# A change to a kernel

A Trainium2 kernel in Tile. Each change is traced through the code before it is run; then its result is given, and at the end why.

## The inputs

From the reference program:

~~~python
D_MODEL = 1024
BATCH = 1
SEQ = 2048
DEPTH = 2
N_MIXERS = 4
CONV_WIDTH = 3
CONV_DIM = D_MODEL
DIL_WINDOWS = (128, 512, 2048)
DIL_RATES = (1, 4, 16)
DIL_HEADS = 8
DIL_HEAD_DIM = D_MODEL // DIL_HEADS
DIL_DIM = DIL_HEADS * DIL_HEAD_DIM
SWA_HALF = 128
SWA_Q_HEADS = 16
SWA_KV_HEADS = 4
SWA_HEAD_DIM = 64
SWA_DIM = SWA_Q_HEADS * SWA_HEAD_DIM
DIFF_HEADS = 8
DIFF_HEAD_DIM = D_MODEL // (2 * DIFF_HEADS)
DIFF_DIM = DIFF_HEADS * 2 * DIFF_HEAD_DIM
Q_BLOCK = 128
ROPE_THETA = 10000.0
NORM_EPS = 1e-6
SUBLN_EPS = 1e-5
NEG_INF = -1e30
kernel_name = "hybrid_interleaved_bidir_encoder"
_drawn_inputs = setup_inputs
def setup_inputs(seed: int = 0) -> dict:
    key = jax.random.key(seed)
    ks = iter(jax.random.split(key, 32))
    nrm = lambda shape, s: jax.random.normal(next(ks), shape, jnp.float32) * s
    D = D_MODEL
    nA, nB, nC, nD = (_layers_of_type(t) for t in range(N_MIXERS))
    G = len(DIL_RATES)
    swa_in = 2 * SWA_DIM + 2 * SWA_KV_HEADS * SWA_HEAD_DIM
    return dict(
        x=nrm((BATCH, SEQ, D), 1.0),
        c=nrm((BATCH, D), 1.0),
        norm_g=1.0 + nrm((DEPTH, D), 0.02),
        w_mod=nrm((DEPTH, D, 3 * D), 0.5 * D ** -0.5),
        b_mod=nrm((DEPTH, 3 * D), 0.02),
        conv_w_in=nrm((nA, D, 4 * CONV_DIM), D ** -0.5),
        conv_k=nrm((nA, CONV_WIDTH, CONV_DIM), CONV_WIDTH ** -0.5),
        conv_w_out=nrm((nA, CONV_DIM, D), CONV_DIM ** -0.5),
        dil_w_in=nrm((nB, D, (2 * G + 2) * DIL_DIM), D ** -0.5),
        dil_w_out=nrm((nB, DIL_DIM, D), DIL_DIM ** -0.5),
        swa_w_in=nrm((nC, D, swa_in), D ** -0.5),
        swa_sink=nrm((nC, SWA_Q_HEADS), 1.0),
        swa_w_out=nrm((nC, SWA_DIM, D), SWA_DIM ** -0.5),
        diff_w_in=nrm((nD, D, 4 * DIFF_DIM), D ** -0.5),
        diff_lambda=nrm((nD, 4, DIFF_HEAD_DIM), 0.1),
        diff_subln_g=1.0 + nrm((nD, 2 * DIFF_HEAD_DIM), 0.02),
        diff_w_out=nrm((nD, DIFF_DIM, D), DIFF_DIM ** -0.5),
        final_g=1.0 + nrm((D,), 0.02),
    )
def setup_inputs(seed=0):
    import zlib
    import numpy as np
    out = dict(_drawn_inputs(seed))
    spreads = {}
    factors = {'norm_g': 5.216, 'final_g': 2.87}
    for name, (base, spread) in spreads.items():
        noise = np.random.default_rng([zlib.crc32(name.encode()), seed]).standard_normal(out[name].shape)
        drawn = base * np.exp(spread * noise) if base else spread * noise
        out[name] = __import__('jax').numpy.asarray(drawn.astype(out[name].dtype))
    for name, factor in factors.items():
        out[name] = (out[name] * factor).astype(out[name].dtype)
    return out
~~~

## The kernel

This version passes the check below.

~~~python
import itertools
import concourse.bass as bass
import concourse.tile as tile
from concourse import mybir
from concourse.masks import make_identity
F32 = mybir.dt.float32
F32R = mybir.dt.float32r
AF = mybir.ActivationFunctionType
ALU = mybir.AluOpType
AX = mybir.AxisListType
PSUM = bass.MemoryType.PSUM
DRAM = bass.MemoryType.DRAM
P = 128
S = 2048
D = 1024
KT = D // P
CH = 512
NCH = S // CH
NH = 8
NG = 3
RATES = (1, 4, 16)
EPS = 1e-6
SCALE = 128.0 ** -0.5
C_C, C_G, C_FG, C_B, C_K, C_END = 0, 8, 24, 32, 80, 104
def build(tc, nc, a):
    V, SC, G, PE, SY = nc.vector, nc.scalar, nc.gpsimd, nc.tensor, nc.sync
    const = tc.alloc_tile_pool(name="const", bufs=1)
    dram = tc.alloc_tile_pool(name="dram", bufs=1, space=DRAM)
    x1_d = [dram.tile([P, KT, CH], F32, name=f"x1_d{c}") for c in range(NCH)]
    q_d = [[dram.tile([P, S], F32, name=f"q_d{h}_{g}") for g in range(NG)] for h in range(NH)]
    k_d = [[dram.tile([P, S], F32, name=f"k_d{h}_{g}") for g in range(NG)] for h in range(NH)]
    z_d = [dram.tile([P, S], F32, name=f"z_d{h}") for h in range(NH)]
    v_d = [dram.tile([S, P], F32, name=f"v_d{h}") for h in range(NH)]
    y_d = [dram.tile([P, S], F32, name=f"y_d{h}") for h in range(NH)]
    st_d = [dram.tile([NG, 2 * S], F32, name=f"st_d{h}") for h in range(NH)]
    al_d = [dram.tile([NG, S], F32, name=f"al_d{h}") for h in range(NH)]
    sm = const.tile([P, C_END], F32, name="sm")
    SY.dma_start(out=sm, in_=a["small"])
    ident = const.tile([P, P], F32, name="ident")
    make_identity(nc, ident)
    ones = const.tile([P, P], F32, name="ones")
    V.memset(ones, 1.0)
    sc = const.tile([P, KT], F32, name="sc")
    SC.activation(out=sc, in_=sm[:, C_C:C_C + KT], func=AF.Silu)
    mod = const.tile([P, 48], F32, name="mod")
    amul = const.tile([P, 2 * KT], F32, name="amul")
    tl = const.tile([P, KT], F32, name="tl")
    small = const.tile([P, 8], F32, name="small")
    ps_mm = tc.alloc_tile_pool(name="ps_mm", bufs=7, space=PSUM)
    ps_s = tc.alloc_tile_pool(name="ps_s", bufs=1, space=PSUM)
    def mod_cols(pool, layer, j0, bufs, kb, on_pe=False, slots=None):
        n = 4 * P
        ps = ps_mm.tile([P, CH], F32, name="mm")
        acc = pool.tile([P, n], F32, name="macc", bufs=1)
        row = ps_s.tile([P, CH], F32, name="ss") if on_pe else None
        for k0 in range(0, KT, kb):
            w = next(slots) if slots else pool.tile([P, kb, n], F32, name="mw", bufs=bufs)
            SY.dma_start(out=w, in_=a["w_mod"][layer, k0 * P:(k0 + kb) * P, j0 * P:j0 * P + n]
                         .rearrange("(k p) n -> p k n", p=P))
            for i in range(kb):
                kt = k0 + i
                if on_pe:
                    PE.matmul(row[0:1, :], sc[:, kt:kt + 1], w[:, i, :], start=kt == 0, stop=kt == KT - 1)
                elif kt == 0:
                    V.tensor_scalar(out=acc, in0=w[:, i, :], scalar1=sc[:, 0:1], scalar2=None, op0=ALU.mult)
                else:
                    V.scalar_tensor_tensor(out=acc, in0=w[:, i, :], scalar=sc[:, kt:kt + 1], in1=acc,
                                           op0=ALU.mult, op1=ALU.add)
        col = layer * 24 + j0
        if on_pe:
            SC.copy(out=acc[0:1, :], in_=row[0:1, :])
            for j in range(4):
                PE.transpose(out=ps[:, j:j + 1], in_=acc[0:1, j * P:(j + 1) * P], identity=ident[0:1, 0:1])
            V.tensor_tensor(out=mod[:, col:col + 4], in0=ps[:, 0:4],
                            in1=sm[:, C_B + col:C_B + col + 4], op=ALU.add)
        else:
            for j in range(4):
                PE.transpose(out=ps[:, j * P:(j + 1) * P], in_=acc[:, j * P:(j + 1) * P], identity=ident)
            V.tensor_reduce(out=mod[:, col:col + 4], in_=ps.rearrange("p (j k) -> p j k", k=P),
                            op=ALU.add, axis=AX.X)
            V.tensor_tensor(out=mod[:, col:col + 4], in0=mod[:, col:col + 4],
                            in1=sm[:, C_B + col:C_B + col + 4], op=ALU.add)
        if 8 <= j0 < 16:
            o = layer * KT + j0 - 8
            V.scalar_tensor_tensor(out=amul[:, o:o + 4], in0=mod[:, col:col + 4], scalar=1.0,
                                   in1=sm[:, C_G + o:C_G + o + 4], op0=ALU.add, op1=ALU.mult)
    def load_w(w, raws, src, j0=0, eng=None):
        n = 1024 // src.shape[-1]
        for k0 in range(0, KT, n):
            raw = raws.tile([P, n, src.shape[-1]], F32, name="wraw", bufs=2)
            sl = slice(k0, k0 + n)
            cl = slice(j0, j0 + src.shape[-1])
            SY.dma_start(out=raw, in_=src[:, sl, :])
            SC.copy(out=w[:, 0, sl, cl], in_=raw)
            (eng or G).tensor_tensor(out=w[:, 1, sl, cl], in0=raw, in1=w[:, 0, sl, cl].bitcast(F32), op=ALU.subtract)
    def load_pair(wpool, s0, s1=None, eng=None):
        w = wpool.tile([P, 2, KT, 2 * P], F32R, name="w", bufs=2)
        load_w(w, wpool, s0)
        if s1 is not None:
            load_w(w, wpool, s1, P, eng)
        return w
    def gemm(ps, lhs, rhs, kts=range(KT), start=True, stop=True):
        n = len(kts)
        for i, kt in enumerate(kts):
            for j, (l, r) in enumerate(((0, 0), (0, 1), (1, 0))):
                PE.matmul(ps, lhs(l, kt), rhs(r, kt), start=start and i == 0 and j == 0,
                          stop=stop and i == n - 1 and j == 2)
    def w_of(w, j=0):
        return lambda l, kt: w[:, l, kt, j * P:(j + 1) * P]
    def h_of(slot, lo=0, n=None):
        hi = lo + (n or slot.shape[-1])
        return lambda r, kt: slot[:, r, kt, lo:hi]
    def split(hi, lo, src):
        SC.copy(out=hi, in_=src)
        V.tensor_tensor(out=lo, in0=src, in1=hi.bitcast(F32), op=ALU.subtract)
    def rstd_row(ps, var, r):
        V.tensor_scalar(out=var, in0=ps, scalar1=1.0 / D, scalar2=EPS, op0=ALU.mult, op1=ALU.add)
        SC.activation(out=r, in_=var, func=AF.Sqrt)
        V.reciprocal(out=r, in_=r)
        V.scalar_tensor_tensor(out=var, in0=var, scalar=-0.5, in1=r, op0=ALU.mult, op1=ALU.mult)
        V.tensor_tensor(out=var, in0=var, in1=r, op=ALU.mult)
        V.scalar_tensor_tensor(out=r, in0=var, scalar=1.5, in1=r, op0=ALU.add, op1=ALU.mult)
        return r
    def rstd_cols(sqs, new, r):
        n = r.shape[-1]
        nb = -(-n // P)
        m = n // nb
        ss = ps_s.tile([P, CH], F32, name="ss")
        for j in range(nb):
            for i, sq in enumerate(sqs):
                PE.matmul(ss[0:m, j:j + 1], sq[:, j * m:(j + 1) * m], ones[:, 0:1],
                          start=i == 0, stop=i == len(sqs) - 1)
        diag = new()
        var, rt = small[0:m, 0:nb], small[0:m, 4:4 + nb]
        V.tensor_scalar(out=var, in0=ss[0:m, 0:nb], scalar1=1.0 / D, scalar2=EPS, op0=ALU.mult, op1=ALU.add)
        SC.activation(out=rt, in_=var, func=AF.Sqrt)
        V.reciprocal(out=rt, in_=rt)
        V.scalar_tensor_tensor(out=var, in0=var, scalar=-0.5, in1=rt, op0=ALU.mult, op1=ALU.mult)
        V.tensor_tensor(out=var, in0=var, in1=rt, op=ALU.mult)
        V.scalar_tensor_tensor(out=rt, in0=var, scalar=1.5, in1=rt, op0=ALU.add, op1=ALU.mult)
        bc = ps_s.tile([P, CH], F32, name="ss")
        for j in range(nb):
            d = diag[0:m, j * m:(j + 1) * m]
            if j % 2:
                SC.activation(out=d, in_=ident[0:m, 0:m], func=AF.Copy, scale=rt[:, j:j + 1])
            else:
                V.tensor_scalar(out=d, in0=ident[0:m, 0:m], scalar1=rt[:, j:j + 1], scalar2=None, op0=ALU.mult)
            PE.matmul(bc[:, j * m:(j + 1) * m], ones[0:m, :], d, start=True, stop=True)
        SC.copy(out=r, in_=bc[:, 0:n])
        return r
    class SumSq:
        def __init__(self, pool, n, name="acc", bufs=1, row=True, new=None, acc=None, eng=None):
            self.pool, self.n, self.row = pool, n, row
            self.new = new or (lambda tag: pool.tile([P, CH], F32, name=tag, bufs=1)[:, 0:n])
            self.acc = acc if acc is not None else pool.tile([P, CH], F32, name=name, bufs=bufs)[:, 0:n]
            self.tags = ("sq", "var") if new is None else ("cg", "cv")
            self.count, self.eng = 0, eng or V
        def add(self, x):
            self.count += 1
            if self.count == 1:
                SC.activation(out=self.acc, in_=x, func=AF.Square)
                return
            self.sq = self.new(self.tags[0])
            SC.activation(out=self.sq, in_=x, func=AF.Square)
            if self.row or self.count < KT:
                self.eng.tensor_tensor(out=self.acc, in0=self.acc, in1=self.sq, op=ALU.add)
        def rstd(self, out=None, rpool=None, rname="rstd"):
            if out is None:
                out = (rpool or self.pool).tile([P, CH], F32, name=rname, bufs=1)[:, 0:self.n]
            if self.row:
                ps = ps_s.tile([P, CH], F32, name="ss")[:, 0:self.n]
                PE.matmul(ps, ones, self.acc, start=True, stop=True)
                return rstd_row(ps, self.new(self.tags[1]), out)
            return rstd_cols([self.acc, self.sq], lambda: self.new(self.tags[1]), out)
    def modulate(slot, xs, r, layer, kts=range(KT)):
        for kt in kts:
            x = xs(kt) if callable(xs) else xs[kt]
            o = layer * KT + kt
            am = amul[:, o:o + 1]
            sh = mod[:, layer * 24 + kt:layer * 24 + kt + 1]
            hi, lo = slot[:, 0, kt, :], slot[:, 1, kt, :]
            if kt % 2 == 0:
                V.scalar_tensor_tensor(out=x, in0=x, scalar=am, in1=r, op0=ALU.mult, op1=ALU.mult)
                SC.activation(out=hi, in_=x, func=AF.Identity, bias=sh)
                V.scalar_tensor_tensor(out=lo, in0=x, scalar=sh, in1=hi.bitcast(F32), op0=ALU.add, op1=ALU.subtract)
            else:
                G.tensor_tensor(out=x, in0=x, in1=r, op=ALU.mult)
                V.tensor_scalar(out=x, in0=x, scalar1=am, scalar2=sh, op0=ALU.mult, op1=ALU.add)
                SC.copy(out=hi, in_=x)
                G.tensor_tensor(out=lo, in0=x, in1=hi.bitcast(F32), op=ALU.subtract)
    def load_x1(pool, src, bufs):
        x = pool.tile([P, CH], F32, name="xk", bufs=bufs)[:, 0:src.shape[-1]]
        SY.dma_start(out=x, in_=src)
        return x
    def load_xs(pool, src, o, n, bufs):
        return [load_x1(pool, src[:, kt, o:o + n], bufs) for kt in range(KT)]
    def norm(pool, slot, xs, layer):
        n = slot.shape[-1]
        s = SumSq(pool, n)
        for x in xs:
            s.add(x)
        modulate(slot, xs, s.rstd(), layer)
    wp = tc.alloc_tile_pool(name="wp", bufs=2, side="right")
    hp = tc.alloc_tile_pool(name="hA", bufs=1, side="right")
    yp = tc.alloc_tile_pool(name="yp", bufs=2)
    def y_tile():
        return yp.tile([P, 2, KT, CH], F32R, name="y")
    rp = tc.alloc_tile_pool(name="rp", bufs=1)
    NA = 342
    hA = [hp.tile([P, 2, KT, NA], F32R, name="hA0")]
    xslots = iter([t[:, q, 0:NA] for t in [yp.tile([P, 16, CH], F32, name="y") for i in range(2)] for q in range(16)])
    stages = [hp.tile([P, 2, KT, NA], F32, name=f"hA{i}").rearrange("p l k n -> p (l k n)") for i in (2, 1)]
    wslots = itertools.cycle([st[:, i * 1024:(i + 1) * 1024].rearrange("p (k n) -> p k n", k=2)
                              for st in stages for i in range(5)])
    rA, xA = {}, {}
    def start_x(i):
        xA[i] = [next(xslots) for kt in range(KT)]
        for kt, x in enumerate(xA[i]):
            SY.dma_start(out=x, in_=a["x"][:, kt, i * NA:(i + 1) * NA])
    acc = []
    def prep(lp, i):
        def new(tag):
            return lp.tile([P, NA], F32, name=tag)
        if i:
            sq = SumSq(lp, NA, new=new, acc=acc[0])
            for x in xA[i]:
                sq.add(x)
            rA[i] = sq.rstd(next(xslots))
            hA.append(hp.tile([P, 2, KT, NA], F32R, name=f"hA{i}"))
            modulate(hA[i], xA[i], rA[i], 0)
            return
        start_x(0)
        mod_cols(lp, 0, 0, 2, 2, False, wslots)
        sq = SumSq(lp, NA, row=False, new=new, acc=next(xslots), eng=G)
        for x in xA[0]:
            sq.add(x)
        rA[0] = sq.rstd(next(xslots))
        mod_cols(lp, 0, 8, 2, 2, False, wslots)
        w = load_pair(wp, a["w0"][0], a["w0"][1])
        modulate(hA[0], xA[0], rA[0], 0, range(KT // 2))
        mod_cols(lp, 0, 12, 2, 2, True, wslots)
        mod_cols(lp, 0, 4, 2, 2, False, wslots)
        modulate(hA[0], xA[0], rA[0], 0, range(KT // 2, KT))
        start_x(1)
        acc.append(next(xslots))
        wz = load_pair(wp, a["w0"][2], a["w0"][3])
        start_x(2)
        return w, wz
    bgs = iter([(0, 16), (0, 20), (1, 0), (1, 4), (1, 8), (1, 12), (1, 16), (1, 20)])
    def in_proj(half, hs, ys):
        lp = tc.alloc_tile_pool(name=f"l0{half}", bufs=2)
        n_in = [NA] * 3 if half == 0 else [CH] * 2
        offs = [sum(n_in[:i]) for i in range(len(n_in))]
        tot, nt = sum(n_in), max(n_in)
        def conv_in(t, w, i):
            o, n = offs[i], n_in[i]
            pc = ps_mm.tile([P, CH], F32, name="mm")[:, 0:n]
            gemm(pc, w_of(w, 0), h_of(hs[i]))
            px = ps_mm.tile([P, CH], F32, name="mm")[:, 0:n]
            gemm(px, w_of(w, 1), h_of(hs[i]))
            cg = lp.tile([P, nt], F32, name="cg")[:, 0:n]
            SC.copy(out=cg, in_=pc)
            V.tensor_tensor(out=t[:, 1 + o:1 + o + n], in0=px, in1=cg, op=ALU.mult)
        def gates(w, i):
            n = min(n_in[i], S // 2 - offs[i])
            pz = ps_mm.tile([P, CH], F32, name="mm")[:, 0:n]
            gemm(pz, w_of(w, 0), h_of(hs[i], 0, n))
            pb = ps_mm.tile([P, CH], F32, name="mm")[:, 0:n]
            gemm(pb, w_of(w, 1), h_of(hs[i], 0, n))
            u = lp.tile([P, nt], F32, name="u", bufs=len(n_in))[:, 0:n]
            SC.activation(out=u, in_=pz, func=AF.Silu)
            V.tensor_tensor(out=u, in0=pb, in1=u, op=ALU.mult)
            return u
        def conv_out(e, t, u, i):
            o, n = offs[i], u.shape[-1]
            cv = lp.tile([P, nt], F32, name="cv")[:, 0:n]
            kc = [sm[:, C_K + q * KT + e:C_K + q * KT + e + 1] for q in range(3)]
            SC.activation(out=cv, in_=t[:, o:o + n], func=AF.Copy, scale=kc[0])
            V.scalar_tensor_tensor(out=cv, in0=t[:, o + 1:o + 1 + n], scalar=kc[1], in1=cv,
                                   op0=ALU.mult, op1=ALU.add)
            V.scalar_tensor_tensor(out=cv, in0=t[:, o + 2:o + 2 + n], scalar=kc[2], in1=cv,
                                   op0=ALU.mult, op1=ALU.add)
            V.tensor_tensor(out=cv, in0=cv, in1=u, op=ALU.mult)
            for c in range(2):
                lo, hi = max(o, c * CH), min(o + n, (c + 1) * CH)
                if lo < hi:
                    sl = slice(lo - c * CH, hi - c * CH)
                    split(ys[c][:, 0, e, sl], ys[c][:, 1, e, sl], cv[:, lo - o:hi - o])
        for e in range(KT):
            t = lp.tile([P, 1028], F32, name="t")
            if half or e:
                w = load_pair(wp, a["w0"][4 * e], a["w0"][4 * e + 1])
            if half == 0:
                V.memset(t[:, 0:1], 0.0)
            else:
                V.tensor_copy(out=t[:, 0:1], in_=tl[:, e:e + 1])
                V.memset(t[:, tot + 1:tot + 2], 0.0)
            if half == 0 and e == 0:
                w, wz = prep(lp, 0)
                us = []
                for i in range(len(n_in)):
                    if i < 2:
                        prep(lp, i + 1)
                    conv_in(t, w, i)
                    us.append(gates(wz, i))
                ys += [y_tile(), y_tile()]
                for i in range(len(n_in)):
                    conv_out(e, t, us[i], i)
            else:
                for i in range(len(n_in)):
                    conv_in(t, w, i)
                w = load_pair(wp, a["w0"][4 * e + 2], a["w0"][4 * e + 3])
                for i in range(len(n_in)):
                    conv_out(e, t, gates(w, i), i)
            if half == 0:
                V.tensor_copy(out=tl[:, e:e + 1], in_=t[:, S // 2:S // 2 + 1])
            if e % 2:
                mod_cols(lp, *next(bgs), 2, 1)
        lp.release()
    ys = []
    in_proj(0, hA, ys)
    hp.release()
    def wo0(pd):
        return load_pair(wp, a["wo0"][2 * pd], a["wo0"][2 * pd + 1], V)
    hp = tc.alloc_tile_pool(name="hB", bufs=2, side="right")
    op = tc.alloc_tile_pool(name="oA", bufs=1)
    hB = []
    ss = [SumSq(op, CH, f"acc{c}") for c in range(2)]
    for pd in range(KT // 2):
        w = wo0(pd)
        for c in range(2):
            for j in range(2):
                d = 2 * pd + j
                x = op.tile([P, CH], F32, name="xo", bufs=2)
                SY.dma_start(out=x, in_=a["x"][:, d, c * CH:(c + 1) * CH])
                ps = ps_mm.tile([P, CH], F32, name="mm")
                gemm(ps, w_of(w, j), h_of(ys[c]))
                V.scalar_tensor_tensor(out=x, in0=ps, scalar=mod[:, 16 + d:17 + d], in1=x,
                                       op0=ALU.mult, op1=ALU.add)
                SY.dma_start(out=x1_d[c][:, d, :], in_=x)
                ss[c].add(x)
        if pd < 2:
            s = hp.tile([P, 2, KT, CH], F32R, name="hB")
            norm(op, s, load_xs(op, a["x"], (pd + 2) * CH, CH, 9), 0)
            hB.append(s)
    r01 = [ss[c].rstd(None, rp, f"r{c}") for c in range(2)]
    op.release()
    ys = [y_tile(), y_tile()]
    in_proj(1, hB, ys)
    hp.release()
    hp = tc.alloc_tile_pool(name="hC", bufs=2, side="right")
    op = tc.alloc_tile_pool(name="oB", bufs=1)
    h1 = {}
    XB = 12
    w = None
    for c in (2, 3):
        xs = load_xs(op, a["x"], c * CH, CH, XB)
        ss = SumSq(op, CH, bufs=2)
        pds = range(KT // 2) if c == 2 else range(KT // 2 - 1, -1, -1)
        keep = {} if c == 2 else keep
        for i, pd in enumerate(pds):
            w = keep.pop(pd) if pd in keep else wo0(pd)
            if c == 2 and pd >= KT // 2 - 2:
                keep[pd] = w
            for j in range(2):
                d = 2 * pd + j
                ps = ps_mm.tile([P, CH], F32, name="mm")
                gemm(ps, w_of(w, j), h_of(ys[c - 2]))
                V.scalar_tensor_tensor(out=xs[d], in0=ps, scalar=mod[:, 16 + d:17 + d], in1=xs[d],
                                       op0=ALU.mult, op1=ALU.add)
                SY.dma_start(out=x1_d[c][:, d, :], in_=xs[d])
                ss.add(xs[d])
            if c == 2 and i in (0, 2):
                cc = i // 2
                h1[cc] = hp.tile([P, 2, KT, CH], F32R, name="hC")
                modulate(h1[cc], lambda kt: load_x1(op, x1_d[cc][:, kt, :], XB), r01[cc], 1)
        r = ss.rstd()
        h1[c] = y_tile()
        modulate(h1[c], xs, r, 1)
    def z_part(w, pr, cs):
        for c in cs:
            for j in range(2):
                ps = ps_mm.tile([P, CH], F32, name="mm")
                gemm(ps, w_of(w, j), h_of(h1[c]))
                zs = op.tile([P, CH], F32, name="xk", bufs=XB)
                SC.activation(out=zs, in_=ps, func=AF.Silu)
                SY.dma_start(out=z_d[2 * pr + j][:, c * CH:(c + 1) * CH], in_=zs)
    wz = [load_pair(wp, a["wz"][0], a["wz"][1]), load_pair(wp, a["wz"][2], a["wz"][3])]
    z_part(wz[0], 0, (0, 1, 2))
    z_part(wz[1], 1, (0, 1, 2))
    z_part(wz[0], 0, (3,))
    z_part(wz[1], 1, (3,))
    for pr in (2, 3):
        z_part(load_pair(wp, a["wz"][2 * pr], a["wz"][2 * pr + 1]), pr, range(NCH))
    op.release()
    rp.release()
    ps_s.release()
    ps_mm.release()
    ps_mm = tc.alloc_tile_pool(name="ps_mm1", bufs=5, space=PSUM)
    ps_q = tc.alloc_tile_pool(name="ps_q", bufs=3, space=PSUM, side="right")
    l1 = tc.alloc_tile_pool(name="l1", bufs=1, side="right")
    cos = l1.tile([P, S], F32, name="cos")
    sin = l1.tile([P, S], F32, name="sin")
    SY.dma_start(out=cos, in_=a["cos"])
    SY.dma_start(out=sin, in_=a["sin"])
    l1v = tc.alloc_tile_pool(name="l1v", bufs=1, side="right")
    for p in range(NCH):
        w = load_pair(wp, a["wv"][p])
        for c in range(NCH):
            vt = l1v.tile([P, 4, 2 * P], F32, name="vt", bufs=2)
            for tb in range(0, 4, 2):
                ps = ps_mm.tile([P, CH], F32, name="mm")
                for j in range(2):
                    gemm(ps[:, j * 2 * P:(j + 1) * 2 * P], h_of(h1[c], (tb + j) * P, P),
                         lambda l, kt: w[:, l, kt, :])
                SC.copy(out=vt[:, tb:tb + 2, :].rearrange("p t n -> p (t n)"), in_=ps)
            for j in range(2):
                SY.dma_start(out=v_d[2 * p + j][c * CH:(c + 1) * CH, :].rearrange("(t q) e -> q t e", q=P),
                             in_=vt[:, :, j * P:(j + 1) * P])
    l1v.release()
    l1r = tc.alloc_tile_pool(name="l1r", bufs=2, side="right")
    LAG = 38
    UN = 24
    EARLY = 14
    HP = 400
    def qk_chunk(w, Rs, r, c):
        n = CH // r
        cs = slice(c * CH, (c + 1) * CH)
        for j in range(2):
            ps = ps_mm.tile([P, CH], F32, name="mm")
            gemm(ps, w_of(w, j), h_of(h1[c]))
            sw = l1r.tile([P, CH], F32, name="sw", bufs=1)
            SC.copy(out=sw[0:64], in_=ps[64:128])
            SC.copy(out=sw[64:128], in_=ps[0:64])
            m1 = l1r.tile([P, CH], F32, name="m1", bufs=1)
            V.tensor_tensor(out=m1, in0=ps, in1=cos[:, cs], op=ALU.mult)
            G.tensor_tensor(out=sw, in0=sw, in1=sin[:, cs], op=ALU.mult)
            V.tensor_tensor(out=Rs[j].rearrange("p (r j) -> p j r", r=r)[:, c * n:(c + 1) * n, :],
                            in0=m1.rearrange("p (j r) -> p j r", r=r),
                            in1=sw.rearrange("p (j r) -> p j r", r=r), op=ALU.add)
    def qk_store(Rs, hd, g):
        SY.dma_start(out=q_d[hd][g], in_=Rs[0])
        SY.dma_start(out=k_d[hd][g], in_=Rs[1])
    for hd in range(NH):
        for g in range(NG):
            u = (hd * NG + g) * 2
            w = load_pair(wp, a["wqk"][u], a["wqk"][u + 1])
            Rs = [l1r.tile([P, S], F32, name=f"R{j}", bufs=1) for j in range(2)]
            cs = (3, 2, 0, 1)
            if (hd, g) == (NH - 1, NG - 1):
                cs = (3, 2)
            for c in cs:
                qk_chunk(w, Rs, RATES[g], c)
            if len(cs) == NCH:
                qk_store(Rs, hd, g)
    yp.release()
    mk = tc.alloc_tile_pool(name="mk", bufs=1)
    qkp = tc.alloc_tile_pool(name="qkp", bufs=2)
    prA = tc.alloc_tile_pool(name="prA", bufs=EARLY)
    mask = mk.tile([P, 3 * P], F32, name="mask")
    SY.dma_start(out=mask, in_=a["mask"])
    NB = (16, 4, 1)
    stats, qk, prs, als, vts, zts, Os, po_now, aqs, pts = {}, {}, {}, {}, {}, {}, {}, {}, {}, {}
    def block(g, b):
        res, i = divmod(b, NB[g])
        base = res * (S // RATES[g])
        if g == 2:
            return base, base, [(P, b)], mask[:, 2 * P:3 * P]
        first, last = i == 0, i == NB[g] - 1
        vi = i if g == 0 else 4 * i + res
        parts = [(64 if first else P, vi), (64 if last else P, vi + (1 if g == 0 else 4))]
        return base + i * P, base + max(0, i * P - 64), parts, mask[:, 64 if first else 0:192 if last else 256]
    def dma(**kw):
        return tc.keep_in_program_order(SY.dma_start(**kw))
    def load_qk(hd, g, u):
        if u == 0:
            qk[hd, g] = [qkp.tile([P, S], F32, name=n) for n in ("q", "k")]
            dma(out=qk[hd, g][0], in_=q_d[hd][g])
            dma(out=qk[hd, g][1], in_=k_d[hd][g])
    def pass1(hd, g, u):
        if u == 0 and g == 0:
            stats[hd] = mk.tile([P, NG, 32], F32, name="stat", bufs=2)
        q, k = qk[hd, g]
        stat = stats[hd]
        pq = ps_q.tile([P, 2, 2 * P], F32, name="pq")
        i = (24 * hd + 8 * g + u) % (LAG + 1)
        pr = (prA if i < EARLY else prB).tile([P, 2, 2 * P], F32, name="pr", bufs=EARLY if i < EARLY else LAG + 1 - EARLY)
        prs[hd, g, u] = pr
        for j in range(2):
            b = 2 * u + j
            q0, k0, parts, mask_ap = block(g, b)
            n = sum(m for m, _ in parts)
            cm, cl = (b, 16 + b) if g == 0 else (b // 4 * 8 + b % 4, b // 4 * 8 + 4 + b % 4) if g == 1 else (2 * b, 2 * b + 1)
            m_ap, l_ap = stat[:, g, cm:cm + 1], stat[:, g, cl:cl + 1]
            PE.matmul(pq[:, j, 0:n], q[:, q0:q0 + P], k[:, k0:k0 + n], start=True, stop=True)
            V.tensor_tensor_reduce(out=pr[:, j, 0:n], in0=pq[:, j, 0:n], in1=mask_ap,
                                   scale=-SCALE, scalar=3.0e38, op0=ALU.add, op1=ALU.min, accum_out=m_ap)
            SC.activation(out=pr[:, j, 0:n], in_=pr[:, j, 0:n], func=AF.Exp, scale=-1.0, bias=m_ap, accum_out=l_ap)
    def exchange_a(hd):
        stat = stats.pop(hd)
        pst = ps_t.tile([P, 4, P], F32, name="pt").rearrange("p a q -> p (a q)")
        PE.transpose(out=pst[0:96, 0:P], in_=stat.rearrange("p g c -> p (g c)"), identity=ident)
        sT = at.tile([96, P], F32, name="aQ", bufs=1)
        SC.copy(out=sT[0:32].rearrange("p (r a) -> p r a", r=16),
                in_=pst[0:32, 0:P].rearrange("p (a r) -> p r a", r=16))
        SC.copy(out=sT[32:64].rearrange("p (b a) -> p b a", b=4),
                in_=pst[32:64, 0:P].rearrange("p (a b) -> p b a", b=4))
        SC.copy(out=sT[64:96], in_=pst[64:96, 0:P])
        for g, n in ((0, 16), (1, 4), (2, 1)):
            dma(out=st_d[hd][g].rearrange("(b q a) -> q b a", b=n, q=32),
                         in_=sT[32 * g:32 * g + 32].rearrange("p (b a) -> p b a", b=n))
    def exchange_l(hd):
        aqs[hd] = at.tile([16, NG, 2, P], F32, name="al", bufs=1)
        dma(out=aqs[hd], in_=st_d[hd].rearrange("g (r s a) -> r g s a", s=2, a=P))
    def exchange_b(hd):
        al = aqs.pop(hd)
        ex, l = al[:, :, 0, :], al[:, :, 1, :]
        nm = at.tile([16, 1, P], F32, name="nm", bufs=1)
        V.tensor_tensor(out=nm[:, 0], in0=ex[:, 0], in1=ex[:, 1], op=ALU.min)
        V.tensor_tensor(out=nm[:, 0], in0=nm[:, 0], in1=ex[:, 2], op=ALU.min)
        V.tensor_tensor(out=ex, in0=nm.broadcast_to([16, NG, P]), in1=ex, op=ALU.subtract)
        SC.activation(out=ex, in_=ex, func=AF.Exp)
        V.tensor_tensor(out=l, in0=l, in1=ex, op=ALU.mult)
        V.tensor_tensor(out=nm[:, 0], in0=l[:, 0], in1=l[:, 1], op=ALU.add)
        V.tensor_tensor(out=nm[:, 0], in0=nm[:, 0], in1=l[:, 2], op=ALU.add)
        V.reciprocal(out=nm[:, 0], in_=nm[:, 0])
        V.tensor_tensor(out=ex, in0=ex, in1=nm.broadcast_to([16, NG, P]), op=ALU.mult)
        dma(out=al_d[hd].rearrange("g (r a) -> r g a", a=P), in_=ex)
    def exchange_c(hd):
        aT = at.tile([16, NG, P], F32, name="aT", bufs=1)
        for g, n in ((0, 16), (1, 4), (2, 1)):
            dma(out=aT[:, g, :].rearrange("p (b a) -> p b a", b=n),
                         in_=al_d[hd][g].rearrange("(b q a) -> q b a", b=n, q=16))
        aQ = at.tile([16, 2, P], F32, name="aQ", bufs=1)
        G.tensor_copy(out=aQ[:, 0, :].rearrange("p (a r) -> p r a", r=16),
                      in_=aT[:, 0, :].rearrange("p (r a) -> p r a", r=16))
        G.tensor_copy(out=aQ[:, 1, :].rearrange("p (a b) -> p b a", b=4),
                      in_=aT[:, 1, :].rearrange("p (b a) -> p b a", b=4))
        aqs[hd] = (aQ, aT)
    def exchange_d(hd):
        aQ, aT = aqs.pop(hd)
        pa = ps_t.tile([P, 4, P], F32, name="pt").rearrange("p a q -> p (a q)")
        for g in range(NG):
            PE.transpose(out=pa[:, 16 * g:16 * g + 16], in_=aQ[:, g, :] if g < 2 else aT[:, 2, :],
                         identity=ident[0:16, 0:16])
        als[hd] = at.tile([P, NG * 16], F32, name="alq")
        V.tensor_copy(out=als[hd], in_=pa[:, 0:48])
    def load_v(hd, g, u):
        if u:
            return
        vt = at.tile([P, 20, P], F32, name="v")
        vd = v_d[hd]
        if g == 0:
            dma(out=vt[0:64, 0, :], in_=vd[0:64, :])
            dma(out=vt[:, 1:16, :], in_=vd[64:S - 64, :].rearrange("(j q) e -> q j e", q=P))
            dma(out=vt[0:64, 16, :], in_=vd[S - 64:S, :])
        elif g == 1:
            va = vt.rearrange("p (j c) e -> p j (c e)", c=4)
            dma(out=va[0:64, 0, :], in_=vd[0:256, :].rearrange("(q c) e -> q (c e)", c=4))
            dma(out=va[:, 1:4, :], in_=vd[256:S - 256, :].rearrange("(j q c) e -> q j (c e)", q=P, c=4))
            dma(out=va[0:64, 4, :], in_=vd[S - 256:S, :].rearrange("(q c) e -> q (c e)", c=4))
        else:
            dma(out=vt[:, 0:16, :], in_=vd.rearrange("(q c) e -> q c e", c=16))
        vts[hd, g] = vt
    def scale(hd, g, u):
        pr, al = prs[hd, g, u], als[hd]
        for j in range(2):
            b = 2 * u + j
            n = sum(m for m, _ in block(g, b)[2])
            eng = G if j == 0 and u % 2 == 0 else V
            eng.tensor_scalar(out=pr[:, j, 0:n], in0=pr[:, j, 0:n], scalar1=al[:, 16 * g + b:16 * g + b + 1],
                              scalar2=None, op0=ALU.mult)
    def flip(hd, g, u):
        pr = prs.pop((hd, g, u))
        pt = ps_t.tile([P, 4, P], F32, name="pt")
        ptS = at.tile([P, 4, P], F32, name="ptS", bufs=3)
        half, i = None, 0
        for j in range(2):
            o = 0
            for m, _ in block(g, 2 * u + j)[2]:
                PE.transpose(out=pt[0:m, i, :], in_=pr[:, j, o:o + m], identity=ident)
                if m < P:
                    half = i
                o += m
                i += 1
        lo, hi = (1 if half == 0 else 0), (i - 1 if half == i - 1 else i)
        if u % 3 == 0:
            V.tensor_copy(out=ptS[:, lo:hi, :], in_=pt[:, lo:hi, :])
        else:
            SC.copy(out=ptS[:, lo:hi, :], in_=pt[:, lo:hi, :])
        if half is not None:
            SC.copy(out=ptS[0:64, half, :], in_=pt[0:64, half, :])
        pts[hd, g, u] = ptS
    def apply(hd, g, u):
        if u == 0 and g == 0:
            Os[hd] = at.tile([P, S], F32, name="O")
        vt, ptS = vts[hd, g], pts.pop((hd, g, u))
        if u % 2 == 0:
            po_now[0] = ps_o.tile([P, 4, P], F32, name="po")
        po = po_now[0]
        i = 0
        for j in range(2):
            b = 2 * u + j
            parts = block(g, b)[2]
            for ci, (m, vc) in enumerate(parts):
                PE.matmul(po[:, b % 4, :], vt[0:m, vc, :], ptS[0:m, i, :], start=ci == 0, stop=ci == len(parts) - 1)
                i += 1
        if u % 2 == 0:
            return
        b4 = 2 * (u - 1)
        O = Os[hd]
        src = po.rearrange("p b q -> p (b q)")
        if g == 0:
            SC.copy(out=O[:, b4 * P:(b4 + 4) * P], in_=src)
        else:
            n = 4 // NB[g]
            dst = O.rearrange("p (j r) -> p r j", r=RATES[g])[:, b4 // NB[g]:b4 // NB[g] + n, :]
            V.tensor_tensor(out=dst, in0=src.rearrange("p (r j) -> p r j", r=n), in1=dst, op=ALU.add)
    def z_load(hd, c):
        zts[hd, c] = at.tile([P, CH], F32, name="zt")
        dma(out=zts[hd, c], in_=z_d[hd][:, c * CH:(c + 1) * CH])
    def gate_y(hd, c):
        O, zt = Os[hd], zts.pop((hd, c))
        cs = slice(c * CH, (c + 1) * CH)
        eng = V if c == 0 or hd == NH - 1 else G
        eng.tensor_tensor(out=O[:, cs], in0=O[:, cs], in1=zt, op=ALU.mult)
        if c == 0:
            split(y0[:, 0, hd, :], y0[:, 1, hd, :], O[:, cs])
        if c == NCH - 1:
            G.dma_start(out=y_d[hd], in_=O)
    order = [(hd, g, u) for hd in range(NH) for g in range(NG) for u in range(8)]
    def stream(t):
        units = ((load_qk, -7), (load_v, LAG - 5), (scale, LAG - 3), (flip, LAG), (apply, LAG + 1))
        heads = [(exchange_a, 0), (exchange_l, 1), (exchange_b, 3), (exchange_c, 6), (exchange_d, 11)]
        for c in range(NCH):
            heads.append((lambda hd, c=c: gate_y(hd, c), LAG + 3 + c))
        for c in range(NCH):
            heads.append((lambda hd, c=c: z_load(hd, c), LAG + 1 + c))
        if 0 <= t < len(order):
            pass1(*order[t])
        for what, lag in heads:
            k = t - (UN - 1) - lag
            if k >= 0 and k % UN == 0 and k // UN < NH:
                if what in (exchange_a, exchange_b, exchange_d):
                    with tc.high_priority(HP):
                        what(k // UN)
                else:
                    what(k // UN)
        for what, lag in units:
            if 0 <= t - lag < len(order):
                what(*order[t - lag])
    t = -7
    for c, j in ((0, 0), (0, 1), (1, 0), (1, 1)):
        if j == 0:
            qk_chunk(w, Rs, RATES[NG - 1], c)
        for _ in range(12 if t < 0 else 3):
            if t < EARLY:
                stream(t)
                t += 1
    qk_store(Rs, NH - 1, NG - 1)
    l1r.release()
    l1.release()
    hp.release()
    wp.release()
    ps_mm.release()
    sl2 = tc.alloc_tile_pool(name="sl2", bufs=1, side="right")
    at = tc.alloc_tile_pool(name="at", bufs=2, side="right")
    prB = tc.alloc_tile_pool(name="prB", bufs=1, side="right")
    ps_t = tc.alloc_tile_pool(name="ps_t", bufs=3, space=PSUM)
    ps_o = tc.alloc_tile_pool(name="ps_o", bufs=2, space=PSUM)
    y0 = sl2.tile([P, 2, KT, CH], F32R, name="y0")
    for t in range(t, len(order)):
        stream(t)
    ps_q.release()
    ps_m = tc.alloc_tile_pool(name="ps_m", bufs=3, space=PSUM, side="right")
    def wo1(d):
        if d < 4:
            w = qkp.tile([P, 2, KT, P], F32R, name="q" if d % 2 else "k")
        else:
            w = wp3.tile([P, 2, KT, P], F32R, name="wo", bufs=4)
        load_w(w, at if d < 4 else wp3, a["wo1"][d], 0, V if d % 2 or d > 3 else G)
        return w
    def load_y(slot, c):
        for kt in range(KT):
            yt = load_x1(xp, y_d[kt][:, c * CH:(c + 1) * CH], 12)
            split(slot[:, 0, kt, :], slot[:, 1, kt, :], yt)
    wos = [wo1(d) for d in range(4)]
    early = []
    for t in range(len(order), len(order) + LAG + 7):
        stream(t)
        d, m = divmod(t - len(order), 4)
        if m == 3 and d < 3:
            ps = ps_m.tile([P, CH], F32, name="mo")
            gemm(ps, w_of(wos[d]), h_of(y0), range(KT - 2), stop=False)
            early.append(ps)
        if t == len(order) + LAG:
            prB.release()
            prA.release()
            xp = tc.alloc_tile_pool(name="xp", bufs=12)
            wp3 = tc.alloc_tile_pool(name="wp3", bufs=4)
            xs0 = load_xs(xp, x1_d[0], 0, CH, 12)
            wos.append(wo1(4))
            wos.append(wo1(5))
    for kt in (KT - 2, KT - 1):
        for d in range(3):
            gemm(early[d], w_of(wos[d]), h_of(y0), [kt], start=False, stop=kt == KT - 1)
    at.release()
    ps_o.release()
    ps_t.release()
    ps_m2 = tc.alloc_tile_pool(name="ps_m2", bufs=4, space=PSUM)
    ps_s = tc.alloc_tile_pool(name="ps_s2", bufs=1, space=PSUM)
    o1 = tc.alloc_tile_pool(name="o1", bufs=2, side="right")
    wos.append(wo1(6))
    wos.append(wo1(7))
    def out_chunk(c, lo, n, y, pre=(), xs=None):
        xs = xs or load_xs(xp, x1_d[c], lo, n, 12)
        ss = SumSq(o1, n, bufs=2, row=lo == 0)
        for d in range(KT):
            if d < len(pre):
                ps = pre[d]
            else:
                ps = ps_m2.tile([P, CH], F32, name="mo2")[:, 0:n]
                gemm(ps, w_of(wos[d]), h_of(y, lo, n))
            V.scalar_tensor_tensor(out=xs[d], in0=ps, scalar=mod[:, 40 + d:41 + d], in1=xs[d],
                                   op0=ALU.mult, op1=ALU.add)
            ss.add(xs[d])
        r = ss.rstd()
        for d in range(KT):
            V.scalar_tensor_tensor(out=xs[d], in0=xs[d], scalar=sm[:, C_FG + d:C_FG + d + 1],
                                   in1=r, op0=ALU.mult, op1=ALU.mult)
            SY.dma_start(out=a["out"][:, d, c * CH + lo:c * CH + lo + n], in_=xs[d])
    out_chunk(0, 0, CH, y0, early, xs0)
    for c in range(1, NCH):
        y = o1.tile([P, 2, KT, CH], F32R, name="y1", bufs=2)
        load_y(y, c)
        for lo, n in ([(0, CH)] if c < NCH - 1 else [(0, CH // 2), (CH // 2, CH // 2)]):
            out_chunk(c, lo, n, y)
    for p_ in (o1, wp3, xp, sl2, qkp, mk, ps_s, ps_m2, ps_m, dram, const):
        p_.release()
def kernel(x, c, norm_g, w_mod, b_mod, conv_w_in, conv_k, conv_w_out, dil_w_in, dil_w_out,
           swa_w_in, swa_sink, swa_w_out, diff_w_in, diff_lambda, diff_subln_g, diff_w_out, final_g):
    import numpy as np
    import concourse.bacc as bacc
    from concourse.bass_utils import run_bass_kernel_spmd
    con = np.ascontiguousarray
    x, c, norm_g, w_mod, b_mod = (np.asarray(t) for t in (x, c, norm_g, w_mod, b_mod))
    conv_w_in, conv_k, conv_w_out = (np.asarray(t) for t in (conv_w_in, conv_k, conv_w_out))
    dil_w_in, dil_w_out, final_g = (np.asarray(t) for t in (dil_w_in, dil_w_out, final_g))
    def tiles(w, n=P):
        return con(w.reshape(KT, P, -1, n).transpose(2, 1, 0, 3))
    arrays = {}
    arrays["x"] = con(x[0].reshape(S, KT, P).transpose(2, 1, 0))
    cols = np.concatenate([c.reshape(-1, P), norm_g.reshape(-1, P), final_g.reshape(-1, P),
                           b_mod.reshape(-1, P), conv_k.reshape(-1, P)], axis=0)
    arrays["small"] = con(cols.T)
    arrays["w_mod"] = con(w_mod)
    wi = tiles(conv_w_in[0]).reshape(4, KT, P, KT, P)
    arrays["w0"] = con(wi[[1, 2, 3, 0]].transpose(1, 0, 2, 3, 4)).reshape(4 * KT, P, KT, P)
    arrays["wo0"] = tiles(conv_w_out[0])
    wd = tiles(dil_w_in[0])
    wq = wd[0:24].reshape(NG, NH, P, KT, P)
    wk = wd[24:48].reshape(NG, NH, P, KT, P)
    arrays["wqk"] = con(np.stack([wq, wk], axis=2).transpose(1, 0, 2, 3, 4, 5)).reshape(48, P, KT, P)
    arrays["wv"] = tiles(con(dil_w_in[0][:, 6144:7168]), 2 * P)
    arrays["wz"] = con(wd[56:64])
    arrays["wo1"] = tiles(dil_w_out[0])
    inv = (10000.0 ** (-np.arange(0, P, 2, dtype=np.float64) / P)).astype(np.float32)
    ang = np.arange(S, dtype=np.float32)[:, None] * inv[None, :]
    cs, sn = np.cos(ang).T, np.sin(ang).T
    arrays["cos"] = con(np.concatenate([cs, cs], axis=0))
    arrays["sin"] = con(np.concatenate([-sn, sn], axis=0))
    qi = np.arange(P)[:, None]
    ki = np.arange(P)[None, :]
    band = lambda off: np.where(np.abs(ki + off - qi) <= 64, 0.0, -1e30).astype(np.float32)
    left, right, mid = band(-64), band(64), band(0)
    first = np.where(ki < 64, mid, np.float32(-1e30))
    last = np.where(ki >= 64, mid, np.float32(-1e30))
    arrays["mask"] = con(np.concatenate([left, right, mid], axis=1))
    nc = bacc.Bacc("TRN2", target_bir_lowering=False, num_devices=1)
    aps = {}
    for n, v in arrays.items():
        aps[n] = nc.dram_tensor(f"in_{n}", v.shape, F32, kind="ExternalInput").ap()
    aps["out"] = nc.dram_tensor("out", (P, KT, S), F32, kind="ExternalOutput").ap()
    with tile.TileContext(nc) as tc:
        build(tc, nc, aps)
    r = run_bass_kernel_spmd(nc, [{f"in_{n}": v for n, v in arrays.items()}], core_ids=[0])
    out = np.asarray(r.results[0]["out"]).reshape(P, KT, S)
    return con(out.transpose(2, 1, 0)).reshape(1, S, D)
~~~

## The check

Each version is built for the chip and then run in the instruction-level simulator with its race detector on. The run must end, and the outputs must be finite and agree with the reference within bounds. A version can fail by a data race, a semaphore race, a deadlock, NaN or inf, wrong values, a read of memory that it has not written, or a refusal by the build. The simulator fills memory that was never written with NaN and refuses most reads of bytes that still belong to an earlier tile. Tile gives a tile its slot at its first write; tiles of one tag take their slots in the order in which the code first writes them, while other ready work may be reordered; a deadlock over slots is found when the kernel is built.

## Change 1, to the kernel above

~~~diff
--- before.py
+++ after.py
@@ -48,10 +48,10 @@
     small = const.tile([P, 8], F32, name="small")
     ps_mm = tc.alloc_tile_pool(name="ps_mm", bufs=7, space=PSUM)
     ps_s = tc.alloc_tile_pool(name="ps_s", bufs=1, space=PSUM)
-    def mod_cols(pool, layer, j0, bufs, kb, on_pe=False, slots=None):
+    def mod_cols(pool, layer, j0, bufs, kb, on_pe=False, slots=None, acc=None):
         n = 4 * P
         ps = ps_mm.tile([P, CH], F32, name="mm")
-        acc = pool.tile([P, n], F32, name="macc", bufs=1)
+        acc = pool.tile([P, n], F32, name="macc", bufs=1) if acc is None else acc
         row = ps_s.tile([P, CH], F32, name="ss") if on_pe else None
         for k0 in range(0, KT, kb):
             w = next(slots) if slots else pool.tile([P, kb, n], F32, name="mw", bufs=bufs)
@@ -67,23 +67,25 @@
                     V.scalar_tensor_tensor(out=acc, in0=w[:, i, :], scalar=sc[:, kt:kt + 1], in1=acc,
                                            op0=ALU.mult, op1=ALU.add)
         col = layer * 24 + j0
-        if on_pe:
-            SC.copy(out=acc[0:1, :], in_=row[0:1, :])
-            for j in range(4):
-                PE.transpose(out=ps[:, j:j + 1], in_=acc[0:1, j * P:(j + 1) * P], identity=ident[0:1, 0:1])
-            V.tensor_tensor(out=mod[:, col:col + 4], in0=ps[:, 0:4],
-                            in1=sm[:, C_B + col:C_B + col + 4], op=ALU.add)
-        else:
-            for j in range(4):
-                PE.transpose(out=ps[:, j * P:(j + 1) * P], in_=acc[:, j * P:(j + 1) * P], identity=ident)
-            V.tensor_reduce(out=mod[:, col:col + 4], in_=ps.rearrange("p (j k) -> p j k", k=P),
-                            op=ALU.add, axis=AX.X)
-            V.tensor_tensor(out=mod[:, col:col + 4], in0=mod[:, col:col + 4],
-                            in1=sm[:, C_B + col:C_B + col + 4], op=ALU.add)
-        if 8 <= j0 < 16:
-            o = layer * KT + j0 - 8
-            V.scalar_tensor_tensor(out=amul[:, o:o + 4], in0=mod[:, col:col + 4], scalar=1.0,
-                                   in1=sm[:, C_G + o:C_G + o + 4], op0=ALU.add, op1=ALU.mult)
+        def finish():
+            if on_pe:
+                SC.copy(out=acc[0:1, :], in_=row[0:1, :])
+                for j in range(4):
+                    PE.transpose(out=ps[:, j:j + 1], in_=acc[0:1, j * P:(j + 1) * P], identity=ident[0:1, 0:1])
+                V.tensor_tensor(out=mod[:, col:col + 4], in0=ps[:, 0:4],
+                                in1=sm[:, C_B + col:C_B + col + 4], op=ALU.add)
+            else:
+                for j in range(4):
+                    PE.transpose(out=ps[:, j * P:(j + 1) * P], in_=acc[:, j * P:(j + 1) * P], identity=ident)
+                V.tensor_reduce(out=mod[:, col:col + 4], in_=ps.rearrange("p (j k) -> p j k", k=P),
+                                op=ALU.add, axis=AX.X)
+                V.tensor_tensor(out=mod[:, col:col + 4], in0=mod[:, col:col + 4],
+                                in1=sm[:, C_B + col:C_B + col + 4], op=ALU.add)
+            if 8 <= j0 < 16:
+                o = layer * KT + j0 - 8
+                V.scalar_tensor_tensor(out=amul[:, o:o + 4], in0=mod[:, col:col + 4], scalar=1.0,
+                                       in1=sm[:, C_G + o:C_G + o + 4], op0=ALU.add, op1=ALU.mult)
+        return finish
     def load_w(w, raws, src, j0=0, eng=None):
         n = 1024 // src.shape[-1]
         for k0 in range(0, KT, n):
@@ -208,13 +210,13 @@
     rp = tc.alloc_tile_pool(name="rp", bufs=1)
     NA = 342
     hA = [hp.tile([P, 2, KT, NA], F32R, name="hA0")]
-    xslots = iter([t[:, q, 0:NA] for t in [yp.tile([P, 16, CH], F32, name="y") for i in range(2)] for q in range(16)])
+    free = iter([t[:, q, :] for t in [yp.tile([P, 16, CH], F32, name="y") for i in range(2)] for q in range(16)])
     stages = [hp.tile([P, 2, KT, NA], F32, name=f"hA{i}").rearrange("p l k n -> p (l k n)") for i in (2, 1)]
     wslots = itertools.cycle([st[:, i * 1024:(i + 1) * 1024].rearrange("p (k n) -> p k n", k=2)
                               for st in stages for i in range(5)])
     rA, xA = {}, {}
     def start_x(i):
-        xA[i] = [next(xslots) for kt in range(KT)]
+        xA[i] = [next(free)[:, 0:NA] for kt in range(KT)]
         for kt, x in enumerate(xA[i]):
             SY.dma_start(out=x, in_=a["x"][:, kt, i * NA:(i + 1) * NA])
     acc = []
@@ -225,24 +227,27 @@
             sq = SumSq(lp, NA, new=new, acc=acc[0])
             for x in xA[i]:
                 sq.add(x)
-            rA[i] = sq.rstd(next(xslots))
+            rA[i] = sq.rstd(next(free)[:, 0:NA])
             hA.append(hp.tile([P, 2, KT, NA], F32R, name=f"hA{i}"))
             modulate(hA[i], xA[i], rA[i], 0)
             return
         start_x(0)
-        mod_cols(lp, 0, 0, 2, 2, False, wslots)
-        sq = SumSq(lp, NA, row=False, new=new, acc=next(xslots), eng=G)
+        f0 = mod_cols(lp, 0, 0, 2, 2, False, wslots)
+        sq = SumSq(lp, NA, row=False, new=new, acc=next(free)[:, 0:NA], eng=G)
         for x in xA[0]:
             sq.add(x)
-        rA[0] = sq.rstd(next(xslots))
-        mod_cols(lp, 0, 8, 2, 2, False, wslots)
+        rA[0] = sq.rstd(next(free)[:, 0:NA])
+        f0()
+        mod_cols(lp, 0, 8, 2, 2, False, wslots)()
+        f12 = mod_cols(lp, 0, 12, 2, 2, True, wslots, next(free))
         w = load_pair(wp, a["w0"][0], a["w0"][1])
         modulate(hA[0], xA[0], rA[0], 0, range(KT // 2))
-        mod_cols(lp, 0, 12, 2, 2, True, wslots)
-        mod_cols(lp, 0, 4, 2, 2, False, wslots)
+        f4 = mod_cols(lp, 0, 4, 2, 2, False, wslots)
+        f12()
+        f4()
         modulate(hA[0], xA[0], rA[0], 0, range(KT // 2, KT))
         start_x(1)
-        acc.append(next(xslots))
+        acc.append(next(free)[:, 0:NA])
         wz = load_pair(wp, a["w0"][2], a["w0"][3])
         start_x(2)
         return w, wz
@@ -315,7 +320,7 @@
             if half == 0:
                 V.tensor_copy(out=tl[:, e:e + 1], in_=t[:, S // 2:S // 2 + 1])
             if e % 2:
-                mod_cols(lp, *next(bgs), 2, 1)
+                mod_cols(lp, *next(bgs), 2, 1)()
         lp.release()
     ys = []
     in_proj(0, hA, ys)
~~~

### Trace

1. The diff, hunk by hunk.
 - Hunk 1: `mod_cols` gains `acc=None`. A passed buffer replaces the `macc` tile (pool `lp`, one slot, 512 fp32).
 - Hunk 2: everything after the weight loop moves into a closure `finish()`, which is returned. It touches `ps` (tag `mm`), `acc`, `row` (tag `ss`), `mod` and `amul`.
 - Hunk 3: `xslots` becomes `free`, whose pieces are 512 wide instead of 342. `start_x` cuts them back to 342.
 - Hunk 4: `prep` uses `free`. `f0()` now runs after `sq.rstd`, the column-12 product is issued before `load_pair` and the first `modulate`, and `f12()` and `f4()` run together afterwards.
 - Hunk 5: the background call becomes `mod_cols(lp, *next(bgs), 2, 1)()`.

2. Is every returned closure called? There are four calls in `prep`: `f0` then `f0()`, column 8 with a trailing `()`, `f12()` and `f4()`. The background call has its own `()`; it runs at odd `e`, four times per half, so 8 times for the 8 entries of `bgs`. No column of `mod` loses its writer.

3. Does the closure see the right variables? `acc`, `ps`, `row`, `col`, `j0` and `on_pe` are locals of each `mod_cols` call, so `f12` and `f4` hold different sets. The parameter `acc` is local, and the list `acc = []` in `build` is a separate name. The loop variables `w` and `i` are not read in `finish`. `return finish` stands at the level of `def finish()`, outside the `if`, so both paths return it.

4. How many pieces does `free` hand out? Two tiles of 16 give 32.
 - `start_x(0)` takes indices 0..7, the sum-of-squares accumulator 8, `rA[0]` 9, and the column-12 buffer 10.
 - `start_x(1)` takes 11..18, `acc.append` 19, and `start_x(2)` 20..27.
 - `rA[1]` and `rA[2]` take 28 and 29.
 The total is 30 of 32, so `next(free)` never runs dry. The old name `xslots` had uses in `start_x`, in both `rstd` calls, in the `SumSq` of part 0 and in `acc.append`; all five are changed.

5. Shapes. Piece 10 is `[P, 512]` fp32. `SC.copy(out=acc[0:1, :], in_=row[0:1, :])` is 512 to 512. The transposes read `acc[0:1, j*128:(j+1)*128]`, ending at 512 for j=3. A 342-wide piece would have been too short, which is why `free` yields full width. Everything else is cut by `[:, 0:NA]`, matching `r.shape[-1] = 342` in `rstd_cols` (nb=3, m=114). Pieces of different q occupy disjoint 2048-byte ranges.

6. Is any byte of piece 10 read before it is written? On the PE path the loop runs only `PE.matmul(row[0:1, :], ...)`, and `acc` is first touched by the ScalarE copy, which fills partition 0 across 512 columns. The four transposes read partition 0 only. Nothing reads partitions 1..127.

7. The single `macc` slot. Column 0 fills it at `f0 = mod_cols(...)` and frees it after the transposes in `f0()`. Column 8 is created only after `f0()` and finishes at once. Column 12 uses piece 10 and takes no `macc`. Column 4 then takes the slot and `f4()` frees it. Could a second `macc` be first written while an unfinished one holds the slot, with the finisher later in the code? With column 12 on `macc` there would be two tiles of that tag in play, though its `macc` would first be written at `f12()`, behind column 4's writes and ahead of `f4()`: a blocked slot. The argument `next(free)` in `f12 = mod_cols(lp, 0, 12, 2, 2, True, wslots, next(free))` removes that case.

8. The single `ss` slot. `rstd_cols` writes `ss`, reads it, then writes `bc` and reads it in `SC.copy(out=r, in_=bc[:, 0:n])`; this is all emitted before column 12. `row` then takes the slot with its 8 matmuls, start at kt=0 and stop at kt=7. Between these and `f12()` stand `load_pair`, `modulate` and the column-4 `mod_cols`; none of them opens an `ss` tile, since column 4 has `on_pe=False` and so `row = None`. The copy in `f12()` frees it, and the next user is the `rstd` of `prep(lp, 1)`. So no second `start` lands in that bank during the group. The Trainium skill's PSUM page warns that a second `first_mm` in one bank clears the open group's bits; nothing does so here.

9. The `mm` tiles. Each `ps` is first written in `finish`, so a deferred one holds no bank. The order of first writes is columns 0, 8, 12, 4, followed by the gemms; 7 slots suffice and every release follows in code order.

10. Weight staging. `wslots` holds 10 slots and each call takes 4: column 0 takes 0..3, column 8 takes 4..7, column 12 takes 8, 9, 0, 1, column 4 takes 2..5. The order of calls is unchanged. `finish` never reads `w`, so deferring does not lengthen a slot's life. The last accesses still precede the first writes of `hA1` and `hA2`, which reuse those tiles.

11. Reads of `mod` and `amul`. The first `modulate` (kt 0..3) needs `mod[:, 0..3]` from `f0()` and `amul[:, 0..3]` from column 8, both emitted before it. The second (kt 4..7) needs `amul[:, 4..7]` from `f12()` (o = 4) and `mod[:, 4..7]` from `f4()`, both emitted before it. Moving `f0()` behind `rstd` is harmless, because `rstd_cols` reads `ones`, `ident` and `small`, not `mod`.

12. Does the later finish create a wait cycle? In `f0()` the transposes may queue on the PE behind the rstd matmuls, which wait for x loads, ScalarE squares and GpSimd adds. None of those waits on `macc`, `f0` or column 8. For `f12()` the ScalarE copy follows the first `modulate` activations, which depend on column 8 and `rA[0]`, both earlier. Every dependency points backwards.

13. Lifetime of the `y` tiles. Piece 10 lies in the first tile, which `start_x(0)` has already written. Its last access is the transposes of `f12()`, far before `ys += [y_tile(), y_tile()]` and the first writes of those tiles in `conv_out`. The extra piece adds no bytes, as the tiles are unchanged in size.

14. Legality. The ScalarE copy is PSUM to SBUF in fp32, the transposes read SBUF into PSUM, and all operands start at partition 0. The arithmetic and its order per column are the same, so the values should not move.

15. Weighing: no fault was found. The riskiest new access is `row` and piece 10 held across the first `modulate`. It is closed by `f12()` before the second `modulate` and before any other `ss` tile, and by the full-width `next(free)`. The forecast is a pass.

Verdict before the run: it passes the check (chance of passing: 93 in 100).

### Result

The version passed the check.

## Why change 1 passed

A near version deadlocked:

~~~text
DeadlockException: Deadlock detected!
Tile t_1249 (needed by I-1259, InstMemset from kernel.py::299) is waiting for a slot of tag 't' (without tag= or offset=, a tile's tag is its name) of pool 'l00' (bufs=2); all of that tag's slots are held by t_193, t_855.
Tile macc_288 (needed by I-339, InstTensorCopy from kernel.py::72) is waiting for a slot of tag 'macc' (without tag= or offset=, a tile's tag is its name) of pool 'l00' (bufs=1); all of that tag's slots are held by macc_326.
[cut]
~~~

From that version to this one (the hunks that bear on the fault; 3 others are left out):

~~~diff
--- before.py
+++ after.py
@@ -49,8 +49,8 @@
     ps_mm = tc.alloc_tile_pool(name="ps_mm", bufs=7, space=PSUM)
     ps_s = tc.alloc_tile_pool(name="ps_s", bufs=1, space=PSUM)
-    def mod_cols(pool, layer, j0, bufs, kb, on_pe=False, slots=None):
+    def mod_cols(pool, layer, j0, bufs, kb, on_pe=False, slots=None, acc=None):
         n = 4 * P
         ps = ps_mm.tile([P, CH], F32, name="mm")
-        acc = pool.tile([P, n], F32, name="macc", bufs=1)
+        acc = pool.tile([P, n], F32, name="macc", bufs=1) if acc is None else acc
         row = ps_s.tile([P, CH], F32, name="ss") if on_pe else None
         for k0 in range(0, KT, kb):
@@ -211,5 +211,5 @@
     NA = 342
     hA = [hp.tile([P, 2, KT, NA], F32R, name="hA0")]
-    xslots = iter([t[:, q, 0:NA] for t in [yp.tile([P, 16, CH], F32, name="y") for i in range(2)] for q in range(16)])
+    free = iter([t[:, q, :] for t in [yp.tile([P, 16, CH], F32, name="y") for i in range(2)] for q in range(16)])
     stages = [hp.tile([P, 2, KT, NA], F32, name=f"hA{i}").rearrange("p l k n -> p (l k n)") for i in (2, 1)]
     wslots = itertools.cycle([st[:, i * 1024:(i + 1) * 1024].rearrange("p (k n) -> p k n", k=2)
@@ -234,11 +234,11 @@
         start_x(0)
         f0 = mod_cols(lp, 0, 0, 2, 2, False, wslots)
-        sq = SumSq(lp, NA, row=False, new=new, acc=next(xslots), eng=G)
+        sq = SumSq(lp, NA, row=False, new=new, acc=next(free)[:, 0:NA], eng=G)
         for x in xA[0]:
             sq.add(x)
-        rA[0] = sq.rstd(next(xslots))
+        rA[0] = sq.rstd(next(free)[:, 0:NA])
         f0()
         mod_cols(lp, 0, 8, 2, 2, False, wslots)()
-        f12 = mod_cols(lp, 0, 12, 2, 2, True, wslots)
+        f12 = mod_cols(lp, 0, 12, 2, 2, True, wslots, next(free))
         w = load_pair(wp, a["w0"][0], a["w0"][1])
         modulate(hA[0], xA[0], rA[0], 0, range(KT // 2))
~~~

The easiest place to break was the one-slot tag `macc` (`bufs=1`) once finishing was deferred. `f12` is created before `f4`, but on the PE path its accumulator is first written by `SC.copy(out=acc[0:1, :], in_=row[0:1, :])` inside `f12()`. By then the column-4 call has filled its own `macc` through `V.tensor_scalar`, and that tile is freed only by the transposes in `f4()`, which come after `f12()`.

The near version shows this. `macc_288`, needed by the `InstTensorCopy` I-339, waits while `macc_326` holds the slot. Likely these are columns 12 and 4. Two rules from the check's statement decide it: a tile takes its slot at its first write, and tiles of one tag are first written in code order. Column 4's `ps` (tag `mm`) therefore cannot be written before column 12's, whose transposes need that copy, so the cycle closes. The stuck `t_1249` is likely a consequence.

Here `next(free)` gives column 12 its own piece, and `if acc is None else acc` skips the `macc` tile. `free` yields `t[:, q, :]`, 512 wide, because the copy and `acc[0:1, j * P:(j + 1) * P]` reach column 512; a 342-wide piece would not. The draws total 30 of 32.

The trace in hindsight. The forecast was right. Step 7 decided it: it found the blocked `macc` slot that the near version's message reports, and the argument that removes it. Step 7 did not say why column 4's transposes cannot simply run first; the order in step 9, "columns 0, 8, 12, 4", supplies that link. Recounted: 30 of 32 pieces with piece 10 for column 12, four staging slots per call, 8 entries of `bgs` against 8 calls, and 3 blocks of 114 for 342. The pass settles, for the simulator, the doubts about `ss` held across the first `modulate` and about a wait cycle in step 12; a run on the chip is not run.

To carry over. When the finishing half of a helper is deferred into a closure, list for each one-slot tag where each tile is first written and last read in the new order, and check that no later tile takes the slot while its release sits behind the earlier tile's first write.
